# A change to a kernel

A Trainium2 kernel in raw Bass. Each change is traced through the code before it is run; then its result is given, and at the end why.

## The inputs

From the reference program:

~~~python
D_MODEL = 2048
BATCH = 1
SEQ = 256
DEPTH = 1
DEC_BATCH = 1
DEC_SEQ = 64
PAST_LEN = 512
CHUNK = 64
D_MIX = D_MODEL
GM_WIDTH = D_MIX // 2
GM_HEADS = 8
GM_HEAD_DIM = GM_WIDTH // GM_HEADS
GM_CHUNK = 128
M_WIDTH = D_MIX - GM_WIDTH
M_HEAD_DIM = 64
M_HEADS = M_WIDTH // M_HEAD_DIM
M_GROUPS = 4
M_STATE = 128
M_CONV = 4
CONV_DIM = M_WIDTH + 2 * M_GROUPS * M_STATE
SSD_CHUNK = CHUNK
IN_DIM = 2 * GM_WIDTH + M_WIDTH + CONV_DIM + M_HEADS
SPLITS = (GM_WIDTH, 2 * GM_WIDTH, 2 * GM_WIDTH + M_WIDTH, 2 * GM_WIDTH + M_WIDTH + CONV_DIM)
N_EGROUPS = 4
EXPERTS_PER_GROUP = 4
N_EXPERTS = N_EGROUPS * EXPERTS_PER_GROUP
TOP_K_INNER = 2
D_EXPERT = 512
N_MOD = 6
EPS = 1e-6
kernel_name = "hymba_gmlp_ssd_hmoe_stream_step"
~~~

The reference program's inputs, by name, type and shape:

~~~text
x_prompt: float32 [1, 256, 2048]
x_sample: float32 [1, 64, 2048]
state_ssm: float32 [1, 1, 16, 64, 128]
state_conv: float32 [1, 1, 3, 2048]
c_prompt: float32 [1, 2048]
c_sample: float32 [1, 2048]
norm1_g: float32 [1, 2048]
norm2_g: float32 [1, 2048]
w_ada: float32 [1, 2048, 12288]
b_ada: float32 [1, 12288]
w_in: float32 [1, 2048, 5136]
gm_ln_g: float32 [1, 1024]
gm_ln_b: float32 [1, 1024]
gm_w_s: float32 [1, 8, 128, 128]
gm_b_s: float32 [1, 8, 128]
conv_w: float32 [1, 4, 2048]
conv_b: float32 [1, 2048]
dt_bias: float32 [1, 16]
a_log: float32 [1, 16]
d_skip: float32 [1, 16]
mnorm_g: float32 [1, 1024]
w_out: float32 [1, 2048, 2048]
w_router_group: float32 [1, 2048, 4]
b_router_group: float32 [1, 4]
w_router_expert: float32 [1, 2048, 16]
b_router_expert: float32 [1, 16]
w_gate: float32 [1, 16, 2048, 512]
w_up: float32 [1, 16, 2048, 512]
w_down: float32 [1, 16, 512, 2048]
final_norm_g: float32 [2048]
~~~

## The kernel

This version passes the check below. Parts that the changes do not touch are left out, as marked.

~~~python
from contextlib import ExitStack
import concourse.bass as bass
from concourse import mybir
from concourse.alu_op_type import AluOpType as ALU
F32 = mybir.dt.float32
I32 = mybir.dt.int32
U32 = mybir.dt.uint32
ACT = mybir.ActivationFunctionType
AX = mybir.AxisListType
P = 128
D = 2048
KT = D // P
SEQ, DEC = 256, 64
TOK = SEQ + DEC
NT = [128, 128, 64]
OFF = [0, 128, 256]
STREAM = [0, 0, 1]
# ... lines 18 to 25 left out
N = 512
HALF = N // 2
FE = 512
NE = 16
EPS = 1e-6
# ... lines 31 to 35 left out
        self.eng, self.sem, self.n = eng, sem, 0
# ... lines 37 to 47 left out
def trunk(nc, x_prompt, x_sample, state_ssm, state_conv, c_prompt, c_sample, norm1_g, norm2_g, w_ada, b_ada,
# ... lines 49 to 52 left out
    with ctx:
        def sem(name):
            return ctx.enter_context(nc.semaphore(name))
        TOTAL = 53200
        arena = ctx.enter_context(nc.sbuf_tensor("arena", [P, TOTAL], F32))
        ptr = [0]
        def at(off, *dims):
            size = 1
            for d in dims:
                size *= d
            assert off + size <= TOTAL
            v = arena[:, off:off + size]
            if len(dims) == 2:
                v = v.rearrange("p (a b) -> p a b", a=dims[0])
            if len(dims) == 3:
                v = v.rearrange("p (a b c) -> p a b c", a=dims[0], b=dims[1])
            return v
        def take(*dims):
            size = 1
            for d in dims:
                size *= d
            off = ptr[0]
            ptr[0] += size
            return at(off, *dims)
        SLOT = 4096
        W0, W1, A0, A1, E0, E1 = range(6)
        ptr[0] = 4 * SLOT
        ident, upper, after, before, ones, iota = (take(P) for _ in range(6))
        cT = take(KT, 32)
# ... lines 82 to 90 stand in the diff
        bada = take(6, KT)
        gn = take(2, KT)
        modp = take(2, 2, KT)
        modq = take(4, 2, KT)
        hb = take(3, HEADS)
        dtt, adt = take(3, HEADS), take(3, HEADS)
# ... lines 97 to 103 stand in the diff
        xin = at(R1, 16, CW)
        scm = at(R1 + 16 * CW, 4, P)
        SA = R1 + 6144
        xs, Bt, xdt, xdd, y = at(SA, 1024), at(SA + 1024, 512), at(SA + 1536, 1024), at(SA + 2560, 1024), at(SA + 3584, 1024)
        rows8 = at(SA, D)
        rows16 = at(SA + 2048, P)
        gmraw = at(SA + 2560, 8, P)
        straw = at(SA + 3584, 8, P)
        MX = SA + 4608
        mixT = at(MX, 16, TOK)
        csto = at(MX, D)
        HT = MX + 5120
# ... lines 116 to 120 left out
        sq = at(ZB, D)
        vsq = at(MX, 1024)
        TE = VB + 3072
        TA, EM = at(TE, 2, N), at(TE + 1024, 2, N)
        acc = at(TE, 4, CO)
        lng = at(TE, 2, 1024)
        stT = at(TE + 2048, 2, 1024)
        WT = at(TE + 4096, 8, P)
        END = TE + 5120
        stout = at(SA, 16, P)
# ... lines 131 to 139 stand in the diff
        slot_off = [0, SLOT, 2 * SLOT, 3 * SLOT, EB, EB + SLOT]
        slots_ada = [at(o, 2, D) for o in slot_off]
        slots_w = [at(o, 8, N) for o in slot_off]
        yrow = at(0, 6, D)
        Xe, XeT, Ye = at(HT, D), at(HT + 2048, KT, P), at(HT + 4096, D)
        hid, hidT, sil = at(HT + 6144, N), at(HT + 6656, N), at(HT + 7168, N)
        Pm, slotno = at(HT + 7680, 3, P), at(HT + 8064, P)
        g2b, gfin = at(MX, 2, D), at(SA, D)
        ptr[0] = SA + 2048
        top1, top2, mask, gsel, prod = (take(3, NE) for _ in range(5))
        pay = take(3, COLS, 4)
        lg = take(3, 20)
# ... lines 152 to 159 left out
        PB = [ctx.enter_context(nc.psum_tensor(f"bank{i}", [P, N], F32)) for i in range(8)]
        mod_d = nc.dram_tensor("mod_rows", (4, 2, D), F32).ap()
        modf_d = nc.dram_tensor("mod_final", (4, 2, D), F32).ap()
        h2_d = nc.dram_tensor("h2_rows", (TOK, D), F32).ap()
        ye_d = nc.dram_tensor("expert_rows", (4 * TOK, D // 2), F32).ap()
        slot_in = [sem(f"slot{k}_in") for k in range(6)]
        slot_used = [sem(f"slot{k}_used") for k in range(6)]
        x_in = [sem(f"x{j}_in") for j in range(3)]
        cond_in, rows_in, gmraw_in, straw_in, small_in = map(sem, ("cond_in", "rows_in", "gmraw_in", "straw_in", "small_in"))
        consts, pe_consts, cT_clear, cT_ready = map(sem, ("consts", "pe_consts", "cT_clear", "cT_ready"))
        ssq, var, std, xn = map(sem, ("ssq", "var", "std", "xn"))
        xT, hT_v, hT_s = map(sem, ("xT", "hT_v", "hT_s"))
        rowsT, rows_out, gmT, gm_out_v, stTp, st_out = map(sem, ("rowsT", "rows_out", "gmT", "gm_out_v", "stTp", "st_out"))
        modrow_out, mod_stored, modT, mod_ready, h1_v, h1_s = map(
            sem, ("modrow_out", "mod_stored", "modT", "mod_ready", "h1_v", "h1_s"))
        xin_out, raw_saved, conv_acc, conv_silu, pads = map(sem, ("xin_out", "raw_saved", "conv_acc", "conv_silu", "pads"))
        dtp, dt_read, adt_ready, cum, cum_out, spe = map(sem, ("dtp", "dt_read", "adt_ready", "cum", "cum_out", "spe"))
        cs_t, cs_out, cs_stored = map(sem, ("cs_t", "cs_out", "cs_stored"))
        sa_x, sa_s, xs_out, scm_out, xdt_ready = map(sem, ("sa_x", "sa_s", "xs_out", "scm_out", "xdt_ready"))
        ta_ready, seg, e_out, m_ready, ydiag, yoff, y_read = map(
            sem, ("ta_ready", "seg", "e_out", "m_ready", "ydiag", "yoff", "y_read"))
        dstate, state_new, z_out, y_raw, ysq, yvar, ystd, y_ready, yT, yT_out = map(
            sem, ("dstate", "state_new", "z_out", "y_raw", "ysq", "yvar", "ystd", "y_ready", "yT", "yT_out"))
        so_t, so_out, so_stored = map(sem, ("so_t", "so_out", "so_stored"))
        lng_in, v_out, v_cen, v_sq, v_var, v_std, vn_ready, gmv_stored = map(
            sem, ("lng_in", "v_out", "v_cen", "v_sq", "v_var", "v_std", "vn_ready", "gmv_stored"))
# ... lines 186 to 195 stand in the diff
            sem, ("Pm_ready", "info", "idx_ready", "Xe_in", "XTp", "XeT_v", "XeT_s"))
        sil_out, hid_ready, HTp, hidT_ready, Ye_v, Ye_s, iout_ready, scattered, routed = map(
# ... lines 198 to 205 stand in the diff
                 2: ["sa0"], 3: ["sb0"], 4: ["sc0"], 5: ["sd0"], 7: ["se0"], 8: ["sf0", "sa1"],
                 9: ["sb1"], 10: ["sc1"], 11: ["sd1"], 12: ["se1"], 13: ["sf1", "sa2"],
                 14: ["sb2"], 15: ["sc2"], 16: ["sd2"], 17: ["se2"], 18: ["sf2", "mf", "ln"], 19: ["so"],
                 20: ["gm0"], 21: ["gm1"], 22: ["gm2"], 23: ["gu0"]}
        def pos(c):
            return 4 * (3 - c // 4) + c % 4
        POOL_COLS = 640
        def add_rows(eng, step, j, cols):
            n = NT[j]
            r0, r1, xj = yrow[0:n, 2 * j, cols], yrow[0:n, 2 * j + 1, cols], x1[0:n, j, cols]
# ... lines 216 to 223 left out
        def _(sp):
# ... lines 225 to 227 left out
            def ada(slot, m, k):
                sp.dma_start(slots_ada[slot], w_ada_v[:, 2 * k:2 * k + 2, bass.ds(m * D, D)]).then_inc(slot_in[slot], 16)
            def win(slot, n, half):
                sp.dma_start(slots_w[slot], w_in_v[:, 8 * half:8 * half + 8, bass.ds(col_of(n), N)]).then_inc(slot_in[slot], 16)
            def wout(slot, q, half):
                t0 = 8 if half == 0 else 0
                sp.dma_start(slots_w[slot], w_out_v[:, t0:t0 + 8, q * N:q * N + N]).then_inc(slot_in[slot], 16)
            for k in range(16):
                s = k % 4
                if k >= 4:
                    sp.wait_ge(slot_used[s], k // 4)
# ... lines 239 to 247 left out
            def refill(i, c, last):
# ... lines 249 to 251 left out
                for a, k in ((A0, 2), (A1, 3)):
                    sp.wait_ge(slot_used[a], 5 + 2 * n)
                    ada(a, 2 + i, 4 * c + k)
                sp.wait_ge(slot_used[W1], 5 + n)
                win(W1, n + 1, 1)
                if not last:
                    for a, k in ((A0, 0), (A1, 1)):
                        sp.wait_ge(slot_used[a], 6 + 2 * n)
# ... lines 260 to 265 left out
            sp.wait_ge(slot_used[W0], 13)
            win(W0, 9, 0)
            sp.wait_ge(slot_used[A0], 20)
            wout(A0, 0, 0)
            sp.wait_ge(slot_used[A1], 20)
            wout(A1, 0, 1)
            sp.wait_ge(slot_used[W1], 13)
            win(W1, 9, 1)
            for q, (a, b, na, nb) in enumerate(((W0, W1, 14, 14), (A0, A1, 21, 21), (W0, W1, 15, 15)), 1):
                sp.wait_ge(slot_used[a], na)
                wout(a, q, 0)
                sp.wait_ge(slot_used[b], nb)
                wout(b, q, 1)
            order = [(E0, "g", 0), (E1, "g", 1), (A0, "u", 0), (A1, "u", 1), (W0, "d", 0), (W1, "d", 1)]
            before_moe = {E0: 0, E1: 0, A0: 22, A1: 22, W0: 16, W1: 16}
            sp.wait_ge(gT_out, 6)
            sp.wait_ge(gmv_stored, 16)
            def expert(e, i):
                for s, kind, half in order:
                    if not isinstance(i, int) or before_moe[s]:
# ... lines 286 to 292 stand in the diff
                    else:
                        w = w_gate if kind == "g" else w_up
                        src = w[0, bass.ds(e, 1)].rearrange("e (p t) n -> p (e t) n", t=KT)[:, 8 * half:8 * half + 8, :]
                        dst = slots_w[s]
                    sp.dma_start(dst, src).then_inc(slot_in[s], 16)
            expert(0, 0)
            with sp.Fori(1, NE) as e:
                expert(e, e)
            sp.wait_ge(tables, 1)
            passes = sp.value_load(nit[0:1, 0:1].bitcast(I32), min_val=1, max_val=PASSES)
# ... lines 303 to 306 left out
            sp.wait_ge(routed, 1)
            ye_rows = ye_d.rearrange("(r h) (k n) -> r h k n", h=2, k=2)
            for j in range(3):
                for c in range(2):
                    r = c * TOK + OFF[j]
                    for h in range(2):
                        sp.dma_start(yrow[0:NT[j], 2 * j + c, :].rearrange("q (k h n) -> q h k n", k=2, h=2)[:, h],
                                     ye_rows[r:r + NT[j], h]).then_inc(x_in[j], 16)
            for j in range(3):
                n = NT[j]
                dst = y_prompt[0, OFF[j]:OFF[j] + n, :] if j < 2 else y_sample[0]
                sp.wait_ge(out_ready, j + 1)
                sp.dma_start(dst, x1[0:n, j, :]).then_inc(stored, 16)
            sp.wait_ge(stored, 48)
        @block.gpsimd
        def _(pool):
# ... lines 323 to 335 left out
            for r, src in ((0, conv_w[0]), (4, conv_b), (5, state_conv[0, 0])):
                pool.dma_start(rows8[r:r + src.shape[0], :], src).then_inc(rows_in, 16)
            for r, src in ((0, gm_b_s[0]), (8, mnorm_g[0].rearrange("(c p) -> c p", p=P))):
                pool.dma_start(rows16[r:r + 8, :], src).then_inc(rows_in, 16)
            pool.dma_start(gmraw, gm_w_s[0].rearrange("h t s -> t h s")).then_inc(gmraw_in, 16)
            pool.dma_start(straw, state_ssm[0, 0].rearrange("h p n -> (h p) n").rearrange("(c q) n -> q c n", q=P)).then_inc(straw_in, 16)
            pool.dma_start(bada, b_ada[0].rearrange("(m p t) -> p m t", m=6, t=KT)).then_inc(small_in, 16)
            for k, g in enumerate((norm1_g, norm2_g)):
                pool.dma_start(gn[:, k, :], g[0].rearrange("(p t) -> p t", t=KT)).then_inc(small_in, 16)
# ... lines 345 to 354 stand in the diff
                    pool.wait_ge(xin_out, 8 * i + (k + 2))
                    pool.tensor_copy(cst[:, bass.ds(c, 1), 0:3], xin[:, bass.ds(c, 1), SEQ:SEQ + 3])
                    pool.tensor_copy(cst[:, bass.ds(c, 1), 3:6], xin[:, bass.ds(c, 1), CW - 3:CW]).then_inc(raw_saved, 1)
            pool.wait_ge(cs_out, 4)
            pool.dma_start(conv_prompt[0, 0], csto[0:3, :]).then_inc(cs_stored, 16)
            pool.dma_start(conv_sample[0, 0], csto[3:6, :]).then_inc(cs_stored, 16)
            pool.wait_ge(mod_stored, 128)
            pool.dma_start(modq, mod_d.rearrange("m b (p t) -> p m b t", t=KT)).then_inc(modq_in, 16)
            pool.wait_ge(modf_ready, 1)
            pool.dma_start(modf_d.rearrange("m b (p t) -> p m b t", t=KT), modq).then_inc(modf_stored, 16)
            pool.wait_ge(ydiag, 12)
            pool.dma_start(lng[:, 0, :], gm_ln_g[0].partition_broadcast(P)).then_inc(lng_in, 16)
            pool.dma_start(lng[:, 1, :], gm_ln_b[0].partition_broadcast(P)).then_inc(lng_in, 16)
# ... lines 368 to 371 left out
            pool.wait_ge(modf_stored, 16)
            pool.dma_start(x1[0:P, 0, :], x_prompt[0, 0:P, :]).then_inc(xr_in, 16)
            pool.dma_start(x1[0:P, 1, :], x_prompt[0, P:SEQ, :]).then_inc(xr_in, 16)
            pool.dma_start(x1[0:DEC, 2, :], x_sample[0]).then_inc(xr_in, 16)
            pool.wait_ge(so_stored, 32)
            for b in range(2):
                pool.dma_start(g1b[:, b, :], modf_d[0, b].partition_broadcast(P)).then_inc(g1_in, 16)
            pool.wait_ge(vn_ready, 3)
            pool.dma_start(gm_v_sample[0, 0], v[0:DEC, 2, :]).then_inc(gmv_stored, 16)
            pool.wait_ge(slot_used[W1], 14)
            pool.wait_ge(gm_ready, 6)
# ... lines 383 to 388 stand in the diff
            pool.tensor_tensor(o, o, by_t(a2b[0:DEC, 1, :]), ALU.mult).then_inc(h2_sample, 1)
            pool.wait_ge(h2_sample, 2)
# ... lines 391 to 401 stand in the diff
            def gather(i):
                few = few_of(i)
                def rows(n):
                    pool.sem_inc(indirect_due, 1)
                    pool.indirect_dma_start(out=Xe[0:n], out_offset=None, in_=h2_d,
                                            in_offset=bass.IndirectOffsetOnAxis(ap=iin[0:n].bitcast(U32), axis=0),
# ... lines 408 to 412 left out
            def scatter(i):
                few = few_of(i)
                def rows(dst, src, last):
                    pool.sem_inc(indirect_due, 1)
                    pool.indirect_dma_start(out=dst, out_offset=bass.IndirectOffsetOnAxis(ap=iout.bitcast(U32), axis=0),
                                            in_=src, in_offset=None, bounds_check=last, oob_is_err=False).then_inc(scattered, 16)
                with pool.If(few > 0):
# ... lines 420 to 426 stand in the diff
            gather(0)
            pool.sem_inc(Ye_free, 1)
            pool.wait_ge(tables, 1)
            passes = pool.value_load(nit[0:1, 0:1].bitcast(I32), min_val=1, max_val=PASSES)
# ... lines 431 to 433 left out
            with pool.Fori(0, passes) as p:
                with pool.Fori(0, NE) as e:
# ... lines 436 to 444 left out
                    pool.sem_inc(Ye_free, 1)
            pool.wait_ge(Xe_in, 16 * NE * passes + 32)
            pool.sem_inc(routed, 1)
            pool.wait_ge(tail_in, 48)
            for j in range(3):
                pool.wait_ge(x_in[j], 80)
                add_rows(pool, step, j, slice(0, POOL_COLS)).then_inc(xf_pool, 1)
            pool.wait_ge(cs_stored, 32)
        @block.scalar
        def _(act):
            act.sem_inc(modrow_out, 1)
            act.sem_inc(xin_out, 1)
            for b, src in enumerate((c_prompt, c_sample)):
                act.dma_start(craw[:, b, :], src[0].rearrange("(p t) -> p t", t=KT)).then_inc(cond_in, 16)
# ... lines 459 to 517 left out
            def evac(n):
                act.wait_ge(slot_used[W1], 5 + n)
                half = (col_of(n) // N) % 2
                for i, (j, r, p0, c0, w) in enumerate(((0, P, 0, 0, N), (1, P, 0, 0, N), (2, DEC, 0, 0, HALF), (2, DEC, DEC, HALF, HALF))):
                    src = PB[j][p0:p0 + r, 0:w]
                    cols = slice(half * N + c0, half * N + c0 + w)
                    if n < 6:
                        act.activation(z[0:r, j, cols], src, ACT.Silu).then_inc(z_out, 1)
                    elif n < 8:
                        act.activation(v[0:r, j, cols], src, ACT.Gelu_apprx_tanh,
                                       accum_out=st[0:r, 16 + 4 * half + i:17 + 4 * half + i]).then_inc(v_out, 1)
# ... lines 529 to 541 left out
            def hook(name):
# ... lines 543 to 569 left out
                elif kind == "se":
                    act.wait_ge(y_raw, j + 1)
                    for g in range(4):
                        act.activation(xs[0:n, g * SEQ:g * SEQ + SEQ], y[0:n, g * SEQ:g * SEQ + SEQ], ACT.Square,
                                       accum_out=st[0:n, 36 + g:37 + g]).then_inc(ysq, 1)
                    act.wait_ge(yvar, j + 1)
                    act.activation(st[0:n, 44:48], st[0:n, 40:44], ACT.Sqrt).then_inc(ystd, 1)
                elif kind == "sf":
                    act.wait_ge(yT, j + 1)
                    for c in range(8):
                        act.activation(mixT[:, 8 + c, OFF[j]:OFF[j] + n], PB[3 + c // 4][:, P * (c % 4):P * (c % 4) + n],
                                       ACT.Copy, scale=bsm[:, 8 + c:9 + c]).then_inc(yT_out, 1)
                elif name == "so":
                    for k in range(4):
                        act.wait_ge(so_t, k + 1)
                        act.activation(stout[:, 4 * k:4 * k + 4, :], PB[3 + k][:, :].rearrange("p (c n) -> p c n", c=4), ACT.Copy).then_inc(so_out, 1)
                elif name == "ln":
                    vnorm()
                elif kind == "gu":
                    for t in range(3):
                        act.wait_ge(gT, 3 * j + t + 1)
                        act.activation(mixT[:, 4 - 4 * j:8 - 4 * j, OFF[t]:OFF[t] + NT[t]],
                                       PB[3 + t][:, :].rearrange("p (c l) -> p c l", c=4)[:, :, 0:NT[t]], ACT.Copy).then_inc(gT_out, 1)
            act.wait_ge(dt_abs, 1)
            act.activation(spq, spz, ACT.Exp, scale=-1.0).then_inc(spe, 1)
            for n in range(4, 10):
                for quarter in range(4):
                    if quarter == 3:
                        evac(n)
                        if n in (5, 7):
                            if n == 5:
                                act.wait_ge(mod_stored, 64)
                            modrow_move((n + 3) // 2, (n - 5) // 2, 4 + 2 * (n + 1))
# ... lines 603 to 637 stand in the diff
            def xt_out(i):
                for k in (1, 3):
                    act.wait_ge(XTp, 4 * i + (k + 1))
                    act.activation(XeT[:, 4 * k:4 * k + 4, :], PB[2 + k][:, :].rearrange("p (c l) -> p c l", c=4), ACT.Copy).then_inc(XeT_s, 1)
            xt_out(0)
            act.wait_ge(tables, 1)
            passes = act.value_load(nit[0:1, 0:1].bitcast(I32), min_val=1, max_val=PASSES)
            act.sem_inc(Ye_s, 1)
            with act.Fori(0, passes) as p:
                with act.Fori(0, NE) as e:
                    i = NE * p + e
                    act.wait_ge(slot_used[E1], i + 1)
                    act.activation(sil, PB[0][:, :], ACT.Silu).then_inc(sil_out, 1)
                    xt_out(i + 1)
                    act.wait_ge(slot_used[W1], i + 17)
                    act.wait_ge(Ye_free, i + 1)
                    for k in (1, 3):
                        act.activation(Ye[:, k * N:k * N + N], PB[2 + k][:, :], ACT.Copy).then_inc(Ye_s, 1)
            for j in range(3):
# ... lines 657 to 659 left out
                act.activation(yrow[0:n, 2 * j + 1, :], x1[0:n, j, :], ACT.Square, accum_out=st[0:n, 80 + j:81 + j]).then_inc(fsq, 1)
                act.wait_ge(fvar, j + 1)
                act.activation(st[0:n, 86 + j:87 + j], st[0:n, 83 + j:84 + j], ACT.Sqrt).then_inc(fstd, 1)
        @block.tensor
        def _(pe):
            mm, tr = nc.tensor.matmul, nc.tensor.transpose
            def arrived(slot, uses):
                pe.wait_ge(slot_in[slot], 16 * uses)
# ... lines 668 to 673 left out
            def tiles(banks, xT_, t, w, start, stop):
                for j in range(2):
                    mm(banks[j][:, :], lhsT=xT_[:, t, OFF[j]:OFF[j] + P], rhs=w, start=start, stop=stop)
                for k in range(2):
                    last = mm(banks[2][DEC * k:DEC * k + DEC, 0:HALF], lhsT=xT_[:, t, SEQ:TOK], rhs=w[:, HALF * k:HALF * k + HALF],
                              start=start, stop=stop)
                return last
# ... lines 681 to 868 left out
            for n in range(4, 10):
# ... lines 870 to 877 left out
                for quarter in range(4):
                    slot, half = (W0, W1)[quarter // 2], quarter // 2
                    if quarter % 2 == 0:
                        arrived(slot, 5 + n)
                    for t in range(4 * quarter, 4 * quarter + 4):
                        last = tiles(PB[0:3], hT, t, slots_w[slot][:, t % 8, :], t == 0, t == KT - 1)
                    if quarter % 2:
                        last.then_inc(slot_used[slot], 1)
                        if n < 8:
                            if n % 2 == 0 and half == 0:
                                pe.wait_ge(modrow_out, n // 2 + 3)
                                pe.wait_ge(dt_read, 1)
                            for a, slot_a in ((0, A0), (1, A1)):
                                arrived(slot_a, 2 * n + 5 + half)
                                ada(slot_a, 8 * (n % 2) + 4 * half + 2 * a)
# ... lines 893 to 937 stand in the diff
                    mm(PB[6][:, 16 * j:16 * j + 16], lhsT=before if k == j else ones, rhs=mask[:, k, :], start=(k == 0), stop=(k == j))
            for k in range(3):
                last = mm(PB[6][:, 48:64], lhsT=ones, rhs=mask[:, k, :], start=(k == 0), stop=(k == 2))
            last.then_inc(rankp, 1)
            def slot_info(i, e):
                pe.wait_ge(Pm_ready, i + 1)
                for j in range(3):
                    last = mm(PB[7][:, 0:4], lhsT=Pm[:, j, :], rhs=pay[:, j, bass.ds(e, 1), :] if not isinstance(e, int) else pay[:, j, e, :],
# ... lines 946 to 954 left out
            def expert(i, few):
                for bank, s0, s1, base in ((0, E0, E1, 1), (1, A0, A1, 23)):
                    for slot, t0 in ((s0, 0), (s1, 8)):
# ... lines 958 to 966 left out
                        last.then_inc(slot_used[slot], 1)
# ... lines 968 to 1008 left out
        def _(dve):
            V = nc.vector
            step = Steps(dve, dve_step)
            def col(k, n=1, r=P):
                return st[0:r, k:k + n]
            V.memset(cT, 0.0).then_inc(cT_clear, 1)
            V.memset(st, 1.0).then_inc(cT_clear, 1)
# ... lines 1016 to 1019 left out
            V.tensor_scalar(col(3, 3), col(0, 3), 1.0 / D, EPS, ALU.mult, ALU.add).then_inc(var, 1)
            dve.wait_ge(std, 1)
            step(V.reciprocal(col(9, 3), col(6, 3)))
            for j in range(3):
                n = NT[j]
                V.tensor_scalar(x[0:n, j, :], x[0:n, j, :], col(9 + j, 1, n), None, ALU.mult).then_inc(xn, 1)
# ... lines 1026 to 1031 left out
            V.tensor_scalar(st[:, 95:96], bsm[:, 0:1], 1.0, None, ALU.mult).then_inc(rows_out, 1)
            dve.wait_ge(consts, 3)
            for k in range(2):
                dve.wait_ge(gmT, k + 1)
                V.tensor_tensor(WT[:, 4 * k:4 * k + 4, :], PB[1 + k][:, :].rearrange("p (h t) -> p h t", h=4),
                                upper.unsqueeze(1).to_broadcast([P, 4, P]), ALU.mult).then_inc(gm_out_v, 1)
            dve.wait_ge(xT, 16)
# ... lines 1039 to 1046 stand in the diff
                                     bada[:, k:k + 1, :].to_broadcast([P, 2, KT]), ALU.add))
            V.scalar_tensor_tensor(modp[:, 1], modp[:, 1], 1.0, gn[:, 0:1, :].to_broadcast([P, 2, KT]), ALU.add, ALU.mult).then_inc(mod_ready, 2)
            dve.wait_ge(mod_ready, 2)
            dve.wait_ge(hT_s, 8)
            for t in range(KT):
                if t % 3 == 2:
                    continue
                for b, (o, n) in enumerate(((0, SEQ), (SEQ, DEC))):
# ... lines 1055 to 1078 left out
            V.scalar_tensor_tensor(spz, dtt, -1.0, dtt, ALU.mult, ALU.max).then_inc(dt_abs, 1)
# ... lines 1080 to 1109 left out
            def hook(name):
# ... lines 1111 to 1175 left out
                elif name == "ln":
# ... lines 1177 to 1181 left out
                    for t in range(3):
                        r = NT[t]
                        V.tensor_scalar(v[0:r, t, :], v[0:r, t, :], col(60 + t, 1, r), None, ALU.add).then_inc(v_cen, 1)
                    dve.wait_ge(v_sq, 3)
                    V.tensor_scalar(col(66, 3), col(63, 3), 1.0 / GMW, EPS, ALU.mult, ALU.add).then_inc(v_var, 1)
# ... lines 1187 to 1193 left out
                elif kind == "gm":
# ... lines 1195 to 1197 left out
                    for k in range(2):
                        V.tensor_tensor(v[0:n, j, N * k:N * k + N].rearrange("p (h d) -> p h d", h=4),
                                        PB[3 + 2 * (j % 2) + k][0:n, :].rearrange("p (h d) -> p h d", h=4),
                                        bsm[0:n, 4 * k:4 * k + 4].unsqueeze(2).to_broadcast([n, 4, P]), ALU.add).then_inc(mix_read, 1)
                elif kind == "gu":
                    o = N * (1 - j)
                    dve.wait_ge(mix_read, 6)
                    for t in range(3):
                        r = NT[t]
                        dve.wait_ge(u_out, 4 * j + t + 1 + t // 2)
                        V.tensor_tensor(v[0:r, t, o:o + N], v[0:r, t, o:o + N], z[0:r, t, o:o + N], ALU.mult).then_inc(gm_ready, 1)
            for n in range(4, 10):
                for quarter in range(4):
                    for name in HOOKS.get(4 * (n - 4) + quarter, []):
# ... lines 1212 to 1272 stand in the diff
            def first_max(out, vals, m):
                step(V.tensor_tensor(eq, vals, c4(m), ALU.is_equal))
                step(V.tensor_tensor(eq, eq, w4, ALU.mult))
                step(V.tensor_reduce(rt[:, :, 7:8], eq, AX.X, ALU.max))
                step(V.tensor_tensor(out, eq, c4(rt[:, :, 7:8]), ALU.is_equal))
            gl, el = lg[:, :, 0:4], lg[:, :, 4:20]
            step(V.tensor_reduce(rt[:, :, 0:1], gl, AX.X, ALU.max))
            V.tensor_tensor(gw, gl, c4(rt[:, :, 0:1]), ALU.subtract).then_inc(gexp_in, 1)
# ... lines 1281 to 1292 left out
            V.tensor_tensor(rt[:, :, 1:2], rt[:, :, 5:6], rt[:, :, 4:5], ALU.subtract).then_inc(gexp_in, 1)
# ... lines 1294 to 1334 left out
                dve.wait_ge(info, i + 1)
                V.scalar_tensor_tensor(itab[:, one(i)], PB[7][:, 1:2], out_mul[:, one(i)], out_add[:, one(i)], ALU.mult, ALU.add)
                V.tensor_copy(gtab[:, one(i)], PB[7][:, 2:3])
                V.tensor_scalar(iin.bitcast(U32), PB[7][:, 0:1], float(OOB), None, ALU.add).then_inc(idx_ready, 1)
            payload(0)
# ... lines 1340 to 1345 stand in the diff
                payload(p)
                rank(p)
            slot_tables(slice(NE, COLS))
            step(V.tensor_reduce(rt[:, 0, 0:1], PB[6][:, 48:64], AX.X, ALU.max))
            step(V.tensor_scalar(rt[:, 0, 1:2], rt[:, 0, 0:1], float(2 * P), 1.0, ALU.is_gt, ALU.add))
# ... lines 1351 to 1362 left out
            dve.sem_inc(Ye_v, 1)
            dve.sem_inc(hid_ready, 1)
            with dve.Fori(0, passes) as p:
                with dve.Fori(0, NE) as e:
                    i = NE * p + e
                    dve.wait_ge(slot_used[A1], i + 23)
# ... lines 1369 to 1375 left out
                    dve.wait_ge(Ye_free, i + 1)
                    V.tensor_copy(iout.bitcast(U32), itab[:, one(i)]).then_inc(iout_ready, 1)
                    dve.wait_ge(slot_used[W1], i + 17)
# ... lines 1379 to 1416 left out
~~~

## The check

Each version is built for the chip and then run in the instruction-level simulator with its race detector on. The run must end, and the outputs must be finite and agree with the reference within bounds. A version can fail by a data race, a semaphore race, a deadlock, NaN or inf, wrong values, a read of memory that it has not written, or a refusal by the build. The simulator fills memory that was never written with NaN and refuses most reads of bytes that still belong to an earlier tile. The race detector takes semaphore waits and drains, with what follows from them, as order. Queue order serves between TensorE's matmuls and transposes, except in the row-tile case below; on another engine it does not order a compute instruction's write after an earlier compute instruction's read, whatever the distance. It also counts as data races, when nothing orders them, two engines on one PSUM bank and 32-partition quadrant, reads included; two matmuls from different row tiles of one tiling mode into one bank and quadrant; and two Pool instructions in which different Q7 cores both read or both write the same 16 partitions, the cores being counted from each operand's start partition. A wait on an engine's compute instruction covers its earlier compute instructions. Most reads of SBUF or PSUM bytes last written under another tensor's name are refused, padding included.

## Change 1, to the kernel above

~~~diff
--- before.py
+++ after.py
@@ -82,9 +82,10 @@
         craw = take(2, KT)
         modrow = take(2, N)
         wdt = take(KT, HEADS)
-        wr = take(KT, 20)
+        wr = take(2, KT, 20)
         tok = take(3)
-        wrg, wre = take(KT, 4), take(KT, 16)
+        mod2 = take(2, 2, KT)
+        br_raw, wr_sum = take(20), take(40)
         cwT = take(16, 8)
         cst = take(16, 6)
         bsm = take(16)
@@ -97,7 +98,7 @@
         spz, spq, spp = take(3, HEADS), take(3, HEADS), take(3, HEADS)
         edc = take(3, 3, HEADS)
         st = take(96)
-        br = take(20)
+        br = take(2, 20)
         small_end = ptr[0]
         R1 = ptr[0]
         x = at(R1, 3, D)
@@ -131,9 +132,10 @@
         x1 = at(R1, 3, D)
         g1b = at(SA, 2, D)
         sq4 = at(SA + 4096, N)
-        h2T = mixT
+        x1T = [modrow[:, 1, :].rearrange("p (c l) -> p c l", c=4)] * 3
+        x1T_last = [at(MX + N * j, 4, P) for j in range(3)]
         s2b, a2b = at(HT, 2, D), at(HT + 4096, 2, D)
-        h2p = [at(SA, D), at(SA + 2048, D), at(SLOT, D)]
+        h2p = [at(SA, D), at(MX + 2048, D), at(SLOT, D)]
         tmp = modrow[:, 0, :]
         EB = VB
         assert EB + 2 * SLOT == END
@@ -186,10 +188,10 @@
         mixp, mix_read, u_out, gm_ready, gT, gT_out = map(sem, ("mixp", "mix_read", "u_out", "gm_ready", "gT", "gT_out"))
         modq_in, modf_ready, modf_stored, g1_in, s2_in, xr_in = map(
             sem, ("modq_in", "modf_ready", "modf_stored", "g1_in", "s2_in", "xr_in"))
-        outp_read, x1_ready, ssq2, var2, std2, rstd2, h2_ready, h2_sample, tab_clear = map(
-            sem, ("outp_read", "x1_ready", "ssq2", "var2", "std2", "rstd2", "h2_ready", "h2_sample", "tab_clear"))
+        outp_read, x1_ready, ssq2, rstd2, h2_ready, h2_sample, cleared = map(
+            sem, ("outp_read", "x1_ready", "ssq2", "rstd2", "h2_ready", "h2_sample", "cleared"))
         h2_stored = [sem(f"h2_stored{j}") for j in range(3)]
-        h2Tp, h2T_v, h2T_s, lgp = map(sem, ("h2Tp", "h2T_v", "h2T_s", "lgp"))
+        mod2_in, mod2T, wr_prod, wr_ready, x1Tp, x1T_out, lgp = map(sem, ("mod2_in", "mod2T", "wr_prod", "wr_ready", "x1Tp", "x1T_out", "lgp"))
         gexp, gexp_in, mask_ready, rankp, tables, xf_ready, xf_pool = map(
             sem, ("gexp", "gexp_in", "mask_ready", "rankp", "tables", "xf_ready", "xf_pool"))
         Pm_ready, info, idx_ready, Xe_in, XTp, XeT_v, XeT_s = map(
@@ -198,8 +200,8 @@
             sem, ("sil_out", "hid_ready", "HTp", "hidT_ready", "Ye_v", "Ye_s", "iout_ready", "scattered", "routed"))
         tail_in, fsq, fvar, fstd, out_ready, stored = map(
             sem, ("tail_in", "fsq", "fvar", "fstd", "out_ready", "stored"))
-        a_ready, dt_abs, Xe_clear, indirect_due, Ye_free = map(
-            sem, ("a_ready", "dt_abs", "Xe_clear", "indirect_due", "Ye_free"))
+        a_ready, dt_abs, indirect_due, Ye_free = map(
+            sem, ("a_ready", "dt_abs", "indirect_due", "Ye_free"))
         dve_step, pool_step, iota_int, slotno_ready = map(sem, ("dve_step", "pool_step", "iota_int", "slotno_ready"))
         block = ctx.enter_context(nc.Block())
         HOOKS = {0: ["dt", "cs"], 1: ["cum"],
@@ -286,7 +288,6 @@
                         sp.wait_ge(slot_used[s], i + before_moe[s])
                     if isinstance(i, int) and s == W1:
                         sp.wait_ge(h2_stored[2], 16)
-                        sp.wait_ge(h2Tp, 12)
                     if kind == "d":
                         src = w_down[0, bass.ds(e, 1)].rearrange("e (t p) n -> p (e t) n", p=P)[:, 2 * half:2 * half + 2, :]
                         dst = slots_ada[s]
@@ -345,10 +346,10 @@
             for k, g in enumerate((dt_bias, a_log, d_skip)):
                 pool.dma_start(hb[:, k, :], g[0].partition_broadcast(P)).then_inc(small_in, 16)
             pool.dma_start(wdt, w_in[0].rearrange("(p t) n -> p t n", t=KT)[:, :, DT0:DT0 + HEADS]).then_inc(small_in, 16)
-            pool.dma_start(wrg, w_router_group[0].rearrange("(p t) n -> p t n", t=KT)).then_inc(small_in, 16)
-            pool.dma_start(wre, w_router_expert[0].rearrange("(p t) n -> p t n", t=KT)).then_inc(small_in, 16)
-            pool.dma_start(br[:, 0:4], b_router_group[0].partition_broadcast(P)).then_inc(small_in, 16)
-            pool.dma_start(br[:, 4:20], b_router_expert[0].partition_broadcast(P)).then_inc(small_in, 16)
+            pool.dma_start(wr[:, 0, :, 0:4], w_router_group[0].rearrange("(t p) n -> p t n", p=P)).then_inc(small_in, 16)
+            pool.dma_start(wr[:, 0, :, 4:20], w_router_expert[0].rearrange("(t p) n -> p t n", p=P)).then_inc(small_in, 16)
+            pool.dma_start(br_raw[:, 0:4], b_router_group[0].partition_broadcast(P)).then_inc(small_in, 16)
+            pool.dma_start(br_raw[:, 4:20], b_router_expert[0].partition_broadcast(P)).then_inc(small_in, 16)
             with pool.Fori(0, 2) as i:
                 for k in range(8):
                     c = 8 * i + k
@@ -383,6 +384,9 @@
             for b in range(2):
                 pool.dma_start(s2b[:, b, :], modf_d[1, b].partition_broadcast(P)).then_inc(s2_in, 16)
                 pool.dma_start(a2b[:, b, :], modf_d[2, b].partition_broadcast(P)).then_inc(s2_in, 16)
+            pool.wait_ge(x1_ready, 12)
+            pool.wait_ge(ssq2, 12)
+            pool.memset(arena[:, SA + 2048:MX], 0.0).then_inc(cleared, 1)
             pool.wait_ge(s2_in, 64)
             pool.wait_ge(h2_sample, 1)
             o = by_t(h2p[2][0:DEC], out=True)
@@ -391,11 +395,8 @@
             pool.tensor_tensor(o, o, by_t(s2b[0:DEC, 1, :]), ALU.add).then_inc(h2_sample, 1)
             pool.wait_ge(h2_sample, 3)
             pool.dma_start(h2_d[SEQ:TOK, :], h2p[2][0:DEC]).then_inc(h2_stored[2], 16)
-            pool.wait_ge(h2_stored[1], 16)
-            pool.wait_ge(h2Tp, 8)
-            pool.memset(arena[:, SA + 2048:MX], 0.0).then_inc(tab_clear, 1)
             pool.wait_ge(h2_ready, 2)
-            pool.memset(Xe, 0.0).then_inc(Xe_clear, 1)
+            pool.memset(Xe, 0.0).then_inc(cleared, 1)
             last_row, last_result, last_half = pool.to_reg(TOK - 1), pool.to_reg(2 * TOK - 1), pool.to_reg(4 * TOK - 1)
             def few_of(i):
                 return pool.value_load(small_pe[0:1, slice(i, i + 1) if isinstance(i, int) else bass.ds(i, 1)].bitcast(I32), min_val=0, max_val=1)
@@ -420,7 +421,7 @@
                     rows(ye_d, Ye[:, 0:1024], last_half)
                 with pool.Else():
                     rows(ye_d.rearrange("(r h) n -> r (h n)", h=2), Ye, last_result)
-            pool.wait_ge(Xe_clear, 1)
+            pool.wait_ge(cleared, 2)
             for k in range(3):
                 pool.wait_ge(h2_stored[k], 16)
             pool.wait_ge(idx_ready, 1)
@@ -603,35 +604,38 @@
                     for name in HOOKS.get(4 * (n - 4) + quarter, []):
                         hook(name)
             hook("gu1")
-            act.sem_inc(ssq2, 1)
-            with act.Fori(0, 2) as i:
-                for c in range(2):
-                    for j in range(3):
-                        n = NT[j]
-                        act.wait_ge(x1_ready, 6 * i + (3 * c + j + 1))
-                        act.wait_ge(ssq2, 6 * i + (3 * c + j + 1))
-                        act.activation(sq4[0:n], x1[0:n, j, bass.ds(1024 * i + N * c, N)], ACT.Square,
-                                       accum_out=st[0:n, bass.ds(6 * i + (3 * c + j), 1)]).then_inc(ssq2, 1)
-            act.wait_ge(var2, 1)
-            act.activation(st[:, 6:9], st[:, 3:6], ACT.Sqrt).then_inc(std2, 1)
+            act.wait_ge(modf_stored, 16)
+            act.wait_ge(mod_stored, 128)
+            act.dma_start(tmp[0:4 * KT, 0:P], modf_d[1:3].rearrange("m b (t p) -> (m b t) p", p=P)).then_inc(mod2_in, 16)
+            for q in range(4):
+                for j in range(3):
+                    k, n = 3 * q + j, NT[j]
+                    if q:
+                        act.wait_ge(x1Tp, k - 2)
+                        if k > 3:
+                            act.wait_ge(lgp, k - 3)
+                        act.activation(x1T[j][:, :, 0:n], PB[3][:, :].rearrange("p (c l) -> p c l", c=4)[:, :, 0:n], ACT.Copy).then_inc(x1T_out, 1)
+                for j in range(3):
+                    k, n = 3 * q + j, NT[j]
+                    act.wait_ge(x1_ready, k + 1)
+                    if k:
+                        act.wait_ge(ssq2, k)
+                    act.activation(sq4[0:n], x1[0:n, j, N * q:N * q + N], ACT.Square, accum_out=st[0:n, k:k + 1]).then_inc(ssq2, 1)
+            act.wait_ge(var, 2)
+            act.activation(st[:, 6:9], st[:, 3:6], ACT.Sqrt).then_inc(std, 1)
             act.wait_ge(slot_used[W1], 16)
             act.wait_ge(rstd2, 1)
             act.activation(by_t(h2p[2][0:DEC], out=True), by_t(x1[0:DEC, 2, :]), ACT.Copy, scale=st[0:DEC, 11:12]).then_inc(h2_sample, 1)
-            for k in range(3 * 4):
-                if k in (0, 4):
-                    act.wait_ge(h2_ready, k // 4 + 1)
-                    act.dma_start(h2_d[OFF[k // 4]:OFF[k // 4] + P, :], h2p[k // 4]).then_inc(h2_stored[k // 4], 16)
-                if k % 2:
-                    j, q = k // 4, k % 4
-                    act.wait_ge(h2Tp, k + 1)
-                    act.activation(h2T[:, 4 * q:4 * q + 4, OFF[j]:OFF[j] + NT[j]],
-                                   PB[k % 4][:, :].rearrange("p (c l) -> p c l", c=4)[:, :, 0:NT[j]], ACT.Copy).then_inc(h2T_s, 1)
+            for j in range(2):
+                act.wait_ge(h2_ready, j + 1)
+                act.dma_start(h2_d[OFF[j]:OFF[j] + P, :], h2p[j]).then_inc(h2_stored[j], 16)
             act.wait_ge(gexp_in, 1)
             act.activation(gw, gw, ACT.Exp).then_inc(gexp, 1)
             act.wait_ge(gexp_in, 2)
             act.activation(rt[:, :, 2:3], rt[:, :, 1:2], ACT.Exp).then_inc(gexp, 1)
-            act.wait_ge(gexp_in, 2)
+            act.wait_ge(lgp, 12)
             act.wait_ge(h2_stored[0], 16)
+            act.wait_ge(h2_stored[1], 16)
             for b in range(2):
                 act.dma_start(g2b[:, b, :], modf_d[3, b].partition_broadcast(P)).then_inc(tail_in, 16)
             act.dma_start(gfin, final_norm_g.partition_broadcast(P)).then_inc(tail_in, 16)
@@ -893,45 +897,53 @@
                     for name in HOOKS.get(4 * (n - 4) + quarter, []):
                         hook(name)
             hook("gu1")
+            def transpose_x1(q, j):
+                k, n = 3 * q + j, NT[j]
+                pe.wait_ge(x1_ready, k + 1)
+                if q < 3 and k:
+                    pe.wait_ge(x1T_out, k)
+                bank = PB[3] if q < 3 else PB[j]
+                for c in range(4):
+                    last = tr(bank[:, P * c:P * c + n], x1[0:n, j, N * q + P * c:N * q + P * c + P], ident[0:n, 0:n])
+                last.then_inc(x1Tp, 1)
+            def logits(q, j):
+                k, n = 3 * q + j, NT[j]
+                pe.wait_ge(x1T_out, k + 1)
+                if k == 0:
+                    pe.wait_ge(wr_ready, 1)
+                src = x1T[j] if q < 3 else x1T_last[j]
+                for c in range(4):
+                    t = 4 * q + c
+                    last = mm(PB[7][0:n, 32 * k:32 * k + 20], lhsT=src[:, c, 0:n], rhs=wr[:, STREAM[j], t, :], start=(c == 0), stop=(c == 3))
+                last.then_inc(lgp, 1)
             pe.wait_ge(u_out, 8)
             pe.wait_ge(yT_out, 24)
-            with pe.Fori(0, 2) as i:
-                for c, (sa, sb, na, nb) in enumerate(((A0, A1, 21, 21), (W0, W1, 15, 15))):
-                    pe.wait_ge(outp_read, 6 * i + (3 * c + 1))
-                    for half, slot, uses in ((0, sa, na), (1, sb, nb)):
-                        arrived(slot, i + uses)
-                        if half == 1 or c == 1:
-                            pe.wait_ge(gT_out, 6)
-                        for k, t in enumerate(range(8, 16) if half == 0 else (4, 5, 6, 7, 0, 1, 2, 3)):
-                            last = tiles(PB[4 * c:4 * c + 3], mixT, t, slots_w[slot][:, t % 8, :], half == 0 and k == 0, half == 1 and k == 7)
-                        last.then_inc(slot_used[slot], 1)
-            def logits(j):
-                pe.wait_ge(h2T_v, 2 * j + 2)
-                pe.wait_ge(h2T_s, 2 * j + 2)
-                for t in range(KT):
-                    last = mm(PB[7][0:NT[j], 32 * j:32 * j + 20], lhsT=h2T[:, t, OFF[j]:OFF[j] + NT[j]], rhs=wr[:, t, :],
-                              start=(t == 0), stop=(t == KT - 1))
-                last.then_inc(lgp, 1)
-            for k in range(12):
-                j, q = k // 4, k % 4
-                n = NT[j]
-                if q == 0:
-                    if j < 2:
-                        pe.wait_ge(h2_ready, j + 1)
-                    else:
-                        pe.wait_ge(h2_sample, 3)
-                if k == 0:
-                    pe.wait_ge(outp_read, 16)
-                if k >= 4:
-                    pe.wait_ge((h2T_v, h2T_s)[k % 2], (k - 4) // 2 + 1)
-                for c in range(4):
-                    t = 4 * q + c
-                    last = tr(PB[k % 4][:, P * c:P * c + n], h2p[j][0:n, P * t:P * t + P], ident[0:n, 0:n])
-                last.then_inc(h2Tp, 1)
-                if k == 7:
-                    logits(0)
-                    logits(1)
-            logits(2)
+            for q, (sa, sb, uses) in enumerate(((A0, A1, 21), (W0, W1, 15), (A0, A1, 22), (W0, W1, 16))):
+                if q > 1:
+                    pe.wait_ge(outp_read, 3 * q - 3)
+                for half, slot in ((0, sa), (1, sb)):
+                    arrived(slot, uses)
+                    if half == 1 or q:
+                        pe.wait_ge(gT_out, 6)
+                    for k, t in enumerate(range(8, 16) if half == 0 else (4, 5, 6, 7, 0, 1, 2, 3)):
+                        last = tiles(PB[4 * (q % 2):4 * (q % 2) + 3], mixT, t, slots_w[slot][:, t % 8, :], half == 0 and k == 0, half == 1 and k == 7)
+                        if k == 7:
+                            last.then_inc(slot_used[slot], 1)
+                        if q == 0 and half == 1 and k == 3:
+                            pe.wait_ge(mod2_in, 16)
+                            tr(PB[3][:, 0:64], tmp[0:4 * KT, 0:P], ident[0:4 * KT, 0:4 * KT]).then_inc(mod2T, 1)
+                        if q == 0 and half == 1 and k == 6:
+                            pe.wait_ge(wr_prod, 1)
+                            mm(PB[3][:, 0:40], lhsT=ones, rhs=wr_sum, start=True, stop=True).then_inc(mod2T, 1)
+                        if q and 8 * half + k in (4, 7, 10):
+                            j = (8 * half + k - 4) // 3
+                            transpose_x1(q - 1, j)
+                        if q and 8 * half + k in (6, 9, 12):
+                            logits(q - 1, (8 * half + k - 6) // 3)
+            for j in range(3):
+                transpose_x1(3, j)
+            for j in range(3):
+                logits(3, j)
             pe.wait_ge(mask_ready, 1)
             for j in range(3):
                 for k in range(j + 1):
@@ -1039,8 +1051,6 @@
             step(V.memset(xin[:, :, 0:3], 0.0))
             V.tensor_copy(xin[:, :, 3 + SEQ:6 + SEQ], cwT[:, :, 5:8]).then_inc(pads, 1)
             dve.wait_ge(small_in, 176)
-            V.tensor_copy(wr[:, :, 0:4], wrg)
-            V.tensor_copy(wr[:, :, 4:20], wre)
             dve.wait_ge(modT, 1)
             for k in range(2):
                 step(V.tensor_tensor(modp[:, k], PB[6][:, 384 + 32 * k:416 + 32 * k].rearrange("p (t b) -> p b t", b=2),
@@ -1212,61 +1222,68 @@
                         hook(name)
             hook("gu1")
             dve.wait_ge(mod_stored, 128)
-            V.memset(tmp, 0.0).then_inc(outp_read, 4)
-            dve.wait_ge(outp_read, 4)
+            dve.wait_ge(mod2T, 1)
+            step(V.tensor_copy(mod2.rearrange("p m b t -> p (m b t)"), PB[3][:, 0:64]))
+            dve.wait_ge(small_in, 176)
+            prod20 = tmp[:, 0:320].rearrange("p (t e) -> p t e", e=20)
+            for b in range(2):
+                step(V.tensor_tensor(prod20, wr[:, 0], mod2[:, 0, b, :].unsqueeze(2).to_broadcast([P, KT, 20]), ALU.mult))
+                last = V.tensor_reduce(wr_sum[:, 20 * b:20 * b + 20].unsqueeze(2), tmp[:, 0:320].rearrange("p (t e) -> p e t", e=20), AX.X, ALU.add)
+                if b == 0:
+                    step(last)
+            last.then_inc(wr_prod, 1)
+            dve.wait_ge(wr_prod, 1)
+            step(V.tensor_tensor(wr[:, 1], wr[:, 0], mod2[:, 1, 1, :].unsqueeze(2).to_broadcast([P, KT, 20]), ALU.mult))
+            V.tensor_tensor(wr[:, 0], wr[:, 0], mod2[:, 1, 0, :].unsqueeze(2).to_broadcast([P, KT, 20]), ALU.mult).then_inc(wr_ready, 1)
+            dve.wait_ge(mod2T, 2)
+            step(V.tensor_tensor(br, PB[3][:, 0:40].rearrange("p (b e) -> p b e", b=2), br_raw.unsqueeze(1).to_broadcast([P, 2, 20]), ALU.add))
             dve.wait_ge(g1_in, 32)
             dve.wait_ge(xr_in, 48)
-            with dve.Fori(0, 2) as i:
-                for c, slot in enumerate((A1, W1)):
-                    dve.wait_ge(slot_used[slot], i + (21, 15)[c])
-                    for j in range(3):
-                        n = NT[j]
-                        cols = bass.ds(1024 * i + N * c, N)
-                        k = 6 * i + (3 * c + j + 5)
-                        if j < 2:
-                            last = V.tensor_tensor(tmp, PB[4 * c + j][:, :], g1b[:, 0, cols], ALU.mult)
-                        else:
-                            for h in range(2):
-                                q = slice(DEC * h, DEC * h + DEC)
-                                last = V.tensor_tensor(tmp[0:n, HALF * h:HALF * h + HALF], PB[4 * c + j][q, 0:HALF],
-                                                       g1b[q, 1, bass.ds(1024 * i + (N * c + HALF * h), HALF)], ALU.mult)
-                        last.then_inc(outp_read, 1)
-                        dve.wait_ge(outp_read, k)
-                        V.tensor_tensor(x1[0:n, j, cols], x1[0:n, j, cols], tmp[0:n], ALU.add).then_inc(x1_ready, 1)
-                        dve.wait_ge(x1_ready, 6 * i + (3 * c + j + 1))
-            dve.wait_ge(ssq2, 13)
+            for q, (slot, used) in enumerate(((A1, 21), (W1, 15), (A1, 22), (W1, 16))):
+                dve.wait_ge(slot_used[slot], used)
+                for j in range(3):
+                    k, n = 3 * q + j, NT[j]
+                    bank, cols = PB[4 * (q % 2) + j], slice(N * q, N * q + N)
+                    if j < 2:
+                        last = V.tensor_tensor(tmp, bank[:, :], g1b[:, 0, cols], ALU.mult)
+                    else:
+                        for h in range(2):
+                            r, c0 = slice(DEC * h, DEC * h + DEC), HALF * h
+                            last = V.tensor_tensor(tmp[0:n, c0:c0 + HALF], bank[r, 0:HALF], g1b[r, 1, N * q + c0:N * q + c0 + HALF], ALU.mult)
+                    last.then_inc(outp_read, 1)
+                    dve.wait_ge(outp_read, k + 1)
+                    V.tensor_tensor(x1[0:n, j, cols], x1[0:n, j, cols], tmp[0:n], ALU.add).then_inc(x1_ready, 1)
+                    dve.wait_ge(x1_ready, k + 1)
+            for j in range(3):
+                dve.wait_ge(x1Tp, 10 + j)
+                V.tensor_copy(x1T_last[j][:, :, 0:NT[j]], PB[j][:, :].rearrange("p (c l) -> p c l", c=4)[:, :, 0:NT[j]]).then_inc(x1T_out, 1)
+            dve.wait_ge(ssq2, 12)
             V.tensor_tensor(col(0, 3), col(0, 3), col(3, 3), ALU.add)
             step(V.tensor_tensor(col(6, 3), col(6, 3), col(9, 3), ALU.add))
             step(V.tensor_tensor(col(0, 3), col(0, 3), col(6, 3), ALU.add))
-            V.tensor_scalar(col(3, 3), col(0, 3), 1.0 / D, EPS, ALU.mult, ALU.add).then_inc(var2, 1)
-            dve.wait_ge(std2, 1)
+            V.tensor_scalar(col(3, 3), col(0, 3), 1.0 / D, EPS, ALU.mult, ALU.add).then_inc(var, 1)
+            dve.wait_ge(std, 2)
             V.reciprocal(col(9, 3), col(6, 3)).then_inc(rstd2, 1)
             dve.wait_ge(rstd2, 1)
             dve.wait_ge(s2_in, 64)
-            def h2_out(k):
-                j, q = k // 4, k % 4
-                dve.wait_ge(h2Tp, k + 1)
-                V.tensor_copy(h2T[:, 4 * q:4 * q + 4, OFF[j]:OFF[j] + NT[j]],
-                              PB[k % 4][:, :].rearrange("p (c l) -> p c l", c=4)[:, :, 0:NT[j]]).then_inc(h2T_v, 1)
             for j in range(2):
                 o = by_t(h2p[j], out=True)
                 step(V.scalar_tensor_tensor(o, by_t(x1[:, j, :]), col(9 + j), by_t(a2b[:, 0, :]), ALU.mult, ALU.mult))
                 V.tensor_tensor(o, o, by_t(s2b[:, 0, :]), ALU.add).then_inc(h2_ready, 1)
-                if j:
-                    h2_out(0)
-                    h2_out(2)
-            for k in (4, 6, 8, 10):
-                h2_out(k)
-            dve.wait_ge(tab_clear, 1)
+            dve.wait_ge(cleared, 1)
             V.tensor_scalar(tokm, tok, 1.0, -float(OOB), ALU.mult, ALU.add)
             V.tensor_scalar(hi, tok[:, 0:1], 63.5, None, ALU.is_gt)
             V.tensor_scalar(fold, iota, 63.5, -64.0, ALU.is_gt, ALU.mult)
             step(V.memset(rk, -1.0))
             for k in range(3):
                 V.tensor_scalar(w4[:, k, :], iota[:, 0:4], -1.0, 4.0, ALU.mult, ALU.add)
-            dve.wait_ge(lgp, 3)
+            dve.wait_ge(lgp, 12)
+            by_chunk = PB[7][:, 0:384].rearrange("p (q j e) -> p j e q", q=4, j=3)[:, :, 0:20, :]
+            V.tensor_reduce(lg[:, 0:2, :].unsqueeze(3), by_chunk[:, 0:2], AX.X, ALU.add)
+            step(V.tensor_reduce(lg[0:DEC, 2, :].unsqueeze(2), by_chunk[0:DEC, 2], AX.X, ALU.add))
             for j in range(3):
-                last = V.tensor_tensor(lg[0:NT[j], j, :], PB[7][0:NT[j], 32 * j:32 * j + 20], br[0:NT[j], :], ALU.add)
+                last = V.scalar_tensor_tensor(lg[0:NT[j], j, :], lg[0:NT[j], j, :], col(9 + j, 1, NT[j]), br[0:NT[j], STREAM[j], :],
+                                              ALU.mult, ALU.add)
             step(last)
             def c4(a):
                 return a.to_broadcast([P, 3, 4])
@@ -1340,6 +1357,7 @@
             dve.wait_ge(rankp, 1)
             rank(0)
             slot_tables(slice(0, NE))
+            dve.wait_ge(h2_sample, 3)
             pick(0)
             indices(0)
             for p in range(1, PASSES):
~~~

### Trace

1. Hunks in order.
- Tiles: `wr` becomes [P,2,16,20]; `wrg`/`wre` go; `mod2`, `br_raw`, `wr_sum` come; `br` doubles.
- Aliases: `x1T` is modrow row 1; `x1T_last` is MX..MX+1536; `h2p[1]` moves to MX+2048.
- Semaphores are renamed; SP drops `h2Tp`.
- Pool loads the router weights as `(t p)` and clears the tables earlier, under `cleared`.
- ACT loads `tmp` from `modf_d[1:3]`, copies PB[3] to `x1T`, and squares.
- PE transposes x1 in PB[3] (last chunk PB[0..2]), with logits in PB[7].
- DVE scales `wr`, builds `br`, unrolls the output projection, reduces PB[7], and waits `h2_sample` 3 before `pick(0)`.

2. Space. Old takes, in floats: 16384, 768, 512, 32, 1024, 256, 320, 3, 320, 128, 96, 16, 96, 32, 64, 128, 48, 96, 144, 144, 96, 20 give R1 = 20727 (HEADS 16). The change adds 320-320+124+20 = 144, so R1 = 20871. SA is +6144, MX +4608, HT +5120. `slotno` ends at HT+8192; if VB is there, END = 20871+15872+8192+8192 = 53127. That is 292 bytes under 53200 floats. VB's own line is left out. The arena itself does not grow.

3. Arithmetic. Is the feature order consistent? `modf_d` receives modq through `"m b (p t)"`, so it is in natural order. ACT reads it as `(m b t) p`, 64 rows of 128, and the transpose gives mod2[p,m,b,t] = modf[1+m,b,128t+p]. `wr` uses row 128t+p. The x1 chunk at `N * q + P * c` is t = 4q+c. Row 1 is the shift and row 2 the scale, as `s2b`/`a2b` show. The logits are rstd·Σx1·a2·w + Σs2·w + bias, which matches the projection of h2. `wr[:, 1]` is built under a step before `wr[:, 0]` is overwritten, so stream 1 does not get scaled twice.

4. `small_in` 176 means eleven DMAs: bada 1, gn 2, hb 3, wdt 1, router 2, bias 2. It agrees. The router loads have 2048 short runs each, the same run count as the `wdt` load.

5. `tmp`. ACT's DMA waits `modf_stored` 16 and `mod_stored` 128, so source and old contents are settled. PE waits `mod2_in` 16, then transposes K=64 into PB[3] during q=0 half 1, after `gT_out` 6, so the ACT reads of PB[3] are over. DVE waits `mod2T` 1 before copying and before writing `prod20` over `tmp`. The second product follows a stepped reduce. PE's ones matmul into PB[3] waits `wr_prod`, past the DVE read. DVE reads PB[3] after `mod2T` 2 and steps. The first x1 transpose waits `x1_ready` 1, later on DVE. The bank never has two engines at once there.

6. Does this handshake deadlock? PE at q=0 stops at k=3 for the DMA and at k=6 for DVE. DVE at that point waits only `mod_stored`, `mod2T` 1 and `small_in`. ACT has finished gu1 and needs `modf_stored`, which Pool produces before x1 loading. No cycle shows.

7. Output projection. Banks are PB[0:3] for q=0,2 and PB[4:7] for q=1,3; PB[3] and PB[7] stay free. q=0 opens after `u_out` 8, the last ACT evacuation. q=1 waits `gT_out` 6. q=2 waits `outp_read` 3, all of q=0's reads; q=3 waits 6, all of q=1's. DVE starts from 0 now, since the memset's 4 is gone, so the constants fit. Slot uses 21, 15, 22, 16 match SP's refill waits and `before_moe` 22/16.

8. x1T, k = 3q+j on ACT. First trip k=3: waits `x1Tp` 1, writes, `x1T_out` 1. k=4: `x1Tp` 2 and `lgp` 1, so the single buffer is free. PE's second transpose waits `x1T_out` 1 before rewriting PB[3]; its issue order is transpose at 4, logits at 6, transpose at 7, logits at 9. Middle k=6: `x1Tp` 4, `lgp` 3. Last k=11: `x1Tp` 9, `lgp` 8; logits 8 waits `x1T_out` 9. ACT's squares between groups wait on `x1_ready` up to 3q+3, which PE's finishing of group q enables. The chain moves on every trip.

9. Can DVE's `x1T_out` increments be taken for ACT's? DVE waits `x1Tp` 10, and PE issues that transpose only after logits 8 waited for 9. Values 10..12 are therefore DVE's alone.

10. Last chunk. PE writes PB[j] after `x1_ready` 10+j, while DVE may be reading PB[5] or PB[6]: other banks. DVE writes `x1T_last` over mixT after `x1Tp` 10+j, which follows every mixT matmul on PE. `h2p[1]` is MX+2048..4096, clear of 1536. `g2b` over both waits `lgp` 12 and `h2_stored[0]`, `[1]`.

11. PB[7]. Twelve groups at columns 32k, each four matmuls with nothing of that bank in between. The Trainium skill's PSUM page says a `first_mm` clears only bits of the bank and quadrants; finished groups keep their data. The reduce view [P,2,20,4] strides 32, 1, 96, matching k = 3q+j; j=2 reads only 64 partitions. One PSUM input, fp32: legal.

12. Early clearing of SA+2048..MX. Residents are the upper `g1b` and `sq4`. `x1_ready` 12 ends the first, `ssq2` 12 the second. DVE writes tables and `lg` after `cleared` 1, leaving zeros in `lg` rows 64..127 of j=2. Xe's memset waits `h2_ready` 2 and Pool's own `h2_sample` 3.

13. Removed ordering: `lgp` no longer implies that Pool has read `a2b[:, 1]`. `Pm` lies at HT+7680 inside it; the new `h2_sample` 3 wait closes that for `pick(0)`. Where `slotno` (HT+8064) is written is left out; a DVE write before that wait would race. The printed lines do not show one. W1's refill still waits `h2_stored[2]`, and PE no longer reads h2p.

14. Statistics. `ssq2` counts 12 without the seed; ACT waits k before reusing `sq4`. `var` 2 follows one earlier increment in the printed lines; of `std` they show the earlier wait for 1. In-place `lg` updates follow a stepped reduce, and rstd is waited.

15. Weighing: no fault follows from the printed lines. The riskiest access is ACT's rewrite of the single `x1T` buffer, closed by `act.wait_ge(lgp, k - 3)`. The residual doubt is the hidden `slotno` write and the tight arena. The forecast is a pass.

Verdict before the run: it passes the check (chance of passing: 80 in 100).

### Result

The version passed the check.

## Why change 1 passed

A near version failed with a data race:

~~~text
PsumBankConflict: PSUM bank conflict (core 0): PE WRITE(bank7) and the earlier DVE READ(bank7) both use PSUM bank 7, partitions 0-31, and nothing orders them: the earlier instruction is DVE instruction #270 and engine PE is only synchronized with DVE instructions through #269.
Prior Instruction I-4934 : DVE TensorTensor wait:S[lgp]>=1 out=[dt.float32@arena_set+20831:[[53200, 128], [1, 40]]] in=[dt.float32@bank7_set+384:[[512, 128], [1, 40]], dt.float32@arena_set+19683:[[53200, 128], [0, 2], [1, 20]]] op=AluOpType.add  update:S[dve_step]++1
[cut]
~~~

From that version to this one (the hunks that bear on the fault; 2 others are left out):

~~~diff
--- before.py
+++ after.py
@@ -932,10 +932,10 @@
                         if q == 0 and half == 1 and k == 3:
                             pe.wait_ge(mod2_in, 16)
-                            tr(PB[7][:, 448:512], tmp[0:4 * KT, 0:P], ident[0:4 * KT, 0:4 * KT]).then_inc(mod2T, 1)
+                            tr(PB[3][:, 0:64], tmp[0:4 * KT, 0:P], ident[0:4 * KT, 0:4 * KT]).then_inc(mod2T, 1)
+                        if q == 0 and half == 1 and k == 6:
+                            pe.wait_ge(wr_prod, 1)
+                            mm(PB[3][:, 0:40], lhsT=ones, rhs=wr_sum, start=True, stop=True).then_inc(mod2T, 1)
                         if q and 8 * half + k in (4, 7, 10):
                             j = (8 * half + k - 4) // 3
-                            if q == 1 and j == 0:
-                                pe.wait_ge(wr_prod, 1)
-                                mm(PB[7][:, 384:424], lhsT=ones, rhs=wr_sum, start=True, stop=True)
                             transpose_x1(q - 1, j)
                         if q and 8 * half + k in (6, 9, 12):
@@ -1236,5 +1236,6 @@
             step(V.tensor_tensor(wr[:, 1], wr[:, 0], mod2[:, 1, 1, :].unsqueeze(2).to_broadcast([P, KT, 20]), ALU.mult))
             V.tensor_tensor(wr[:, 0], wr[:, 0], mod2[:, 1, 0, :].unsqueeze(2).to_broadcast([P, KT, 20]), ALU.mult).then_inc(wr_ready, 1)
-            dve.wait_ge(wr_ready, 1)
+            dve.wait_ge(mod2T, 2)
+            step(V.tensor_tensor(br, PB[3][:, 0:40].rearrange("p (b e) -> p b e", b=2), br_raw.unsqueeze(1).to_broadcast([P, 2, 20]), ALU.add))
             dve.wait_ge(g1_in, 32)
             dve.wait_ge(xr_in, 48)
@@ -1254,7 +1255,4 @@
                     V.tensor_tensor(x1[0:n, j, cols], x1[0:n, j, cols], tmp[0:n], ALU.add).then_inc(x1_ready, 1)
                     dve.wait_ge(x1_ready, k + 1)
-                if q == 2:
-                    dve.wait_ge(lgp, 1)
-                    step(V.tensor_tensor(br, PB[7][:, 384:424].rearrange("p (b e) -> p b e", b=2), br_raw.unsqueeze(1).to_broadcast([P, 2, 20]), ALU.add))
             for j in range(3):
                 dve.wait_ge(x1Tp, 10 + j)
~~~

The bias sum is the easiest place to break. PE forms it with `mm(PB[3][:, 0:40], lhsT=ones, rhs=wr_sum, start=True, stop=True)`. DVE waits `mod2T` 2, reads it inside `step(...)` to make `br`, and only then starts the q loop. PE's next write to PB[3] is transpose 0, behind `pe.wait_ge(x1_ready, k + 1)`; that increment comes later on DVE, so it covers the read.

The near version put the sum in `PB[7][:, 384:424]`, the bank of the logits, and read it after q == 2 behind `dve.wait_ge(lgp, 1)`. That wait orders DVE after PE, but nothing made a later logits write wait for the read. The message names this: DVE #270 reads bank7 at column 384, while PE is synchronized only through #269, likely the last x1 add of q == 2. Disjoint columns do not help, since the message counts bank and partitions 0-31, and the Trainium skill's PSUM page says the same of the chip.

In this version DVE first reads the logits in PB[7] after `dve.wait_ge(lgp, 12)`, when all twelve logits groups are done. The added `dve.wait_ge(h2_sample, 3)` likely guards another place: Pool's read of `a2b[0:DEC, 1, :]`, whose bytes include `Pm`. No run shown tests its absence.

The trace in hindsight. The forecast was right. Step 5 decided it: DVE's PB[3] read steps, and transpose 0 waits `x1_ready` 1. Step 11 found each logits group to be four matmuls with nothing else of PB[7] between them. Step 2 recounts to R1 = 20871, so `br` starts at 20831 and `br_raw` at 19683, both as in the message; END 53127 leaves 73 floats, 292 bytes. Steps 8 and 9 recount as written. Step 15 ranked `x1T` riskiest, while the near run broke at the bias sum's bank. Step 2 assumed the left-out VB, and step 13 left open the hidden `slotno` write; the pass shows that the build fits and that no race was found there. Step 13 named the `h2_sample` 3 line, which this version has.

To carry over. When a small extra result is parked in a PSUM bank that another engine keeps writing, check for a wait from the reader back to the next writer of that bank and quadrant, even when the columns are disjoint. A wait on the writer's earlier progress orders only one direction.
